# A change to a kernel

A Trainium2 kernel in Tile. Each change is traced through the code before it is run; then its result is given, and at the end why.

## The inputs

From the reference program:

~~~python
D_MODEL = 2048
BATCH = 1
SEQ = 256
DEPTH = 1
GRID_W = 64
CTX_LEN = 256
MLA_HEADS = 8
Q_LORA = 512
KV_LORA = 256
NOPE_DIM = 128
ROPE_DIM = 64
V_DIM = 128
QK_DIM = NOPE_DIM + ROPE_DIM
ROPE_THETA = 10000.0
Q_BLOCK = 128
CHUNK = 128
SGU_GROUPS = 8
SGU_WIDTH = 1024
SGU_GROUP_DIM = SGU_WIDTH // SGU_GROUPS
D_FF = ((8 * D_MODEL // 3 + 255) // 256) * 256
N_BRANCH = 2
N_MOD = 6
EPS = 1e-6
OFF_KVC = Q_LORA
OFF_U = OFF_KVC + KV_LORA + ROPE_DIM
OFF_V = OFF_U + SGU_WIDTH
OFF_GATE = OFF_V + SGU_WIDTH
IN_COLS = OFF_GATE + N_BRANCH * D_MODEL
kernel_name = "hybrid_mla_sgu_prefix_dit_block"
_first_inputs = setup_inputs
_narrow_inputs = setup_inputs
~~~

The reference program's inputs, by name, type and shape:

~~~text
x: float32 [1, 256, 2048]
c: float32 [1, 2048]
ctx: float32 [1, 256, 2048]
c_ctx: float32 [2048]
w_mod: float32 [1, 2048, 12288]
b_mod: float32 [1, 12288]
norm1_g: float32 [1, 2048]
w_in: float32 [1, 2048, 6976]
q_norm_g: float32 [1, 512]
kv_norm_g: float32 [1, 256]
w_uq: float32 [1, 512, 1536]
w_ukv: float32 [1, 256, 2048]
qk_norm_q: float32 [1, 192]
qk_norm_k: float32 [1, 192]
sgu_norm_g: float32 [1, 1024]
sgu_norm_b: float32 [1, 1024]
w_spatial: float32 [1, 8, 128, 128]
b_spatial: float32 [1, 8, 128]
w_br_attn: float32 [1, 1024, 2048]
w_br_sgu: float32 [1, 1024, 2048]
w_out: float32 [1, 2048, 2048]
norm2_g: float32 [1, 2048]
w_ffn_in: float32 [1, 2048, 11264]
w_ffn_out: float32 [1, 5632, 2048]
~~~

## The kernel

This version passes the check below.

~~~python
from contextlib import ExitStack, nullcontext
import numpy as np
import concourse.bass as bass
import concourse.tile as tile
from concourse import mybir
from concourse._compat import with_exitstack
F32 = mybir.dt.float32
F32R = mybir.dt.float32r
AF = mybir.ActivationFunctionType
ALU = mybir.AluOpType
P = 128
D = 2048
KT = D // P
SEQ = 256
CTX = 256
TOK = SEQ + CTX
GRID_W = 64
HEADS = 8
Q_LORA = 512
KV_LORA = 256
NOPE = 128
ROPE = 64
V_DIM = 128
QK_DIM = NOPE + ROPE
CHUNK = 128
GROUPS = 8
SGU_W = 1024
D_FF = 5632
FT = D_FF // P
EPS = 1e-6
OFF_KVC = Q_LORA
OFF_U = OFF_KVC + KV_LORA + ROPE
OFF_V = OFF_U + SGU_W
OFF_GATE = OFF_V + SGU_W
WCOLS = 2048
WHALF = 1024
RAW_BUFS = 7
W_BUFS = 4
GATE_RATE = 2.4
ATT_RATE = 2.6
SGU_RATE = 0.8
MOD_RATE = 1.3
KGROUPS = [list(range(0, 4)), list(range(4, 10)), list(range(10, 16))]
CTX_AT = 5
NATIVE = {0: (0,), 5: (0,), 6: (0,)}
NT_KV, NT_Q, NT_V, NT_U, NT_G = 3, 4, 8, 8, 32
NT_IN = NT_Q + NT_V + NT_U
RW_BMOD, RW_N2, RW_SG, RW_SB, RW_BSP = 0, 16, 20, 22, 24
PR_BMOD = 0
PR_N1 = 96
PR_N2 = PR_N1 + KT
PR_QN = PR_N2 + KT
PR_KVN = PR_QN + 4
PR_GQ = PR_KVN + 2
PR_GK = PR_GQ + 2
PR_END = PR_GK + 2
CST_END = 2 * P + 12 * 8 + 2 * SEQ + 2
def in_chunks():
    out = []
    for g, ks in enumerate(KGROUPS):
        c = max(1, (WCOLS // P) // len(ks))
        out += [(g, list(range(i, min(i + c, NT_IN)))) for i in range(0, NT_IN, c)]
    return out
@with_exitstack
def block_kernel(
    ctx: ExitStack,
    tc: tile.TileContext,
    xT: bass.AP,
    cxT: bass.AP,
    cT: bass.AP,
    prm_d: bass.AP,
    cst_d: bass.AP,
    wmod1: bass.AP,
    wmod2: bass.AP,
    win: bass.AP,
    wkv: bass.AP,
    wgate: bass.AP,
    wuq: bass.AP,
    wuk: bass.AP,
    wuv: bass.AP,
    wsp: bass.AP,
    rows: bass.AP,
    xN: bass.AP,
    wbrs: bass.AP,
    wbra: bass.AP,
    wout: bass.AP,
    wffi: bass.AP,
    wffo: bass.AP,
    out: bass.AP,
):
    nc = tc.nc
    V = nc.vector
    S = nc.scalar
    cp = ctx.enter_context(tc.tile_pool(name="cp", bufs=1))
    wp = ctx.enter_context(tc.tile_pool(name="wp", bufs=W_BUFS))
    gp = ctx.enter_context(tc.tile_pool(name="gp", bufs=66))
    sp = ctx.enter_context(tc.tile_pool(name="sp", bufs=8))
    dp = ctx.enter_context(tc.tile_pool(name="dp", bufs=1, space=bass.MemoryType.DRAM))
    pm = ctx.enter_context(tc.tile_pool(name="pm", bufs=4, space=bass.MemoryType.PSUM))
    pa = ctx.enter_context(tc.tile_pool(name="pa", bufs=4, space=bass.MemoryType.PSUM))
    cnt = [0]
    def uid():
        cnt[0] += 1
        return cnt[0]
    def slot(dt=F32):
        return gp.tile([P, 512], dt, tag="g", name=f"g{uid()}")
    def small(cols, name):
        return sp.tile([P, cols], F32, tag=name, name=f"{name}{uid()}")
    def mmbank():
        return pm.tile([P, 512], F32, tag="mm", name=f"mm{uid()}")
    def auxbank():
        return pa.tile([P, 512], F32, tag="aux", name=f"ax{uid()}")
    prm = cp.tile([P, PR_END], F32, name="prm")
    c_sb = cp.tile([P, KT, 2], F32, name="c_sb")
    cst = cp.tile([P, CST_END], F32, name="cst")
    nc.sync.dma_start(c_sb, cT)
    ones = cp.tile([P, P], F32, name="ones")
    V.memset(ones, 1.0)
    ident = cst[:, 0:P]
    perm = cst[:, P:2 * P]
    sel = cst[:, 2 * P:2 * P + 96].rearrange("p (a b) -> p a b", b=8)
    rcos = cst[:, 2 * P + 96:2 * P + 96 + SEQ]
    rsin = cst[:, 2 * P + 96 + SEQ:2 * P + 96 + 2 * SEQ]
    sel2 = cst[:, 2 * P + 96 + 2 * SEQ:CST_END]
    def load_act(src):
        out = []
        for p in range(KT // 2):
            t = slot()
            nc.sync.dma_start(t.rearrange("p (k t) -> p k t", k=2), src[p])
            out.append(t)
        return out
    xs = load_act(xT)
    nc.sync.dma_start(prm, prm_d)
    nc.sync.dma_start(cst, cst_d)
    def pcol(i):
        return prm[:, i:i + 1]
    sil = cp.tile([P, KT, 2], F32, name="sil")
    S.activation(sil, c_sb, AF.Silu)
    csp = cp.tile([P, KT * 4 + P], F32R, name="csp")
    V.memset(csp[:, KT * 4:].bitcast(F32), 0.0)
    cs4 = csp[:, 0:KT * 4].rearrange("p (k a b) -> p k a b", a=2, b=2)
    S.activation(cs4[:, :, :, 0], sil, AF.Copy)
    V.tensor_tensor(out=cs4[:, :, :, 1], in0=sil, in1=cs4[:, :, :, 0].bitcast(F32), op=ALU.subtract)
    b1p = cp.tile([P, KT], F32, name="b1p")
    V.tensor_scalar_add(b1p, prm[:, PR_BMOD + KT:PR_BMOD + 2 * KT], 1.0)
    eps = cp.tile([P, 1], F32, name="eps")
    V.memset(eps, EPS)
    class W:
        def __init__(self, src, ncols, split=True):
            self.raw = []
            self.parts = []
            for s in range(0, ncols, WHALF):
                n = min(WHALF, ncols - s)
                raw = wp.tile([P, WHALF], F32, tag="raw", name=f"raw{uid()}", bufs=RAW_BUFS)
                nc.sync.dma_start(raw[:, :n], src[P * s:P * (s + n)].rearrange("(p f) -> p f", p=P))
                self.raw.append(raw)
                if split:
                    hi = wp.tile([P, WHALF], F32R, tag="whi", name=f"whi{uid()}")
                    lo = wp.tile([P, WHALF], F32R, tag="wlo", name=f"wlo{uid()}")
                    S.activation(hi[:, :n], raw[:, :n], AF.Copy)
                    V.tensor_tensor(out=lo[:, :n], in0=raw[:, :n], in1=hi[:, :n].bitcast(F32), op=ALU.subtract)
                    self.parts.append((hi, lo))
        def cols(self, c0, n=P):
            hi, lo = self.parts[c0 // WHALF]
            c0 %= WHALF
            return hi[:, c0:c0 + n], lo[:, c0:c0 + n]
    def flat(ap, off, ncols):
        return ap[off:off + P * ncols]
    def mm(out, lhsT, rhs, start=True, stop=True):
        nc.tensor.matmul(out, lhsT, rhs, start=start, stop=stop)
    def mm3(out, a, b, start, stop):
        mm(out, a[0], b[0], start, False)
        mm(out, a[0], b[1], False, False)
        mm(out, a[1], b[0], False, stop)
    def mm_wide(ps, a, act, start, stop):
        if not stop:
            mm(ps, a[0], act, start, False)
            mm(ps[:, 0:256], a[1], act[:, 0:256], False, False)
        else:
            mm(ps[:, 0:256], a[1], act[:, 0:256], start, False)
            mm(ps, a[0], act, False, True)
    def row_bcast(i):
        t = slot()
        nc.sync.dma_start(t, rows[i:i + 1, :].to_broadcast([P, 512]))
        return t
    def split_to(dst_hi, dst_lo, src):
        S.activation(dst_hi, src, AF.Copy)
        V.tensor_tensor(out=dst_lo, in0=src, in1=dst_hi.bitcast(F32), op=ALU.subtract)
    def hilo(t):
        return t[:, 0:256], t[:, 256:512]
    def rsqrt(dst, var, n):
        pp = dst.shape[0]
        a = slot()[:pp, :n]
        b = slot()[:pp, :n]
        S.activation(a, var, AF.Sqrt)
        V.reciprocal(a, a)
        V.tensor_tensor(out=b, in0=var, in1=a, op=ALU.mult)
        V.scalar_tensor_tensor(out=b, in0=b, scalar=-0.5, in1=a, op0=ALU.mult, op1=ALU.mult)
        V.scalar_tensor_tensor(out=dst, in0=b, scalar=1.5, in1=a, op0=ALU.add, op1=ALU.mult)
    def rms_rstd(dst, ps, dim, n):
        v = slot()[:dst.shape[0], :n]
        V.tensor_scalar(out=v, in0=ps, scalar1=1.0 / dim, scalar2=EPS, op0=ALU.mult, op1=ALU.add)
        rsqrt(dst, v, n)
    rst = cp.tile([P, TOK], F32, name="rst")
    ssum = auxbank()
    def stats(tiles, off):
        for p in range(KT // 2):
            sq = slot()
            S.activation(sq, tiles[p], AF.Square)
            for k in range(2):
                i = 2 * p + k
                mm(ssum[:, off:off + 256], ones, sq[:, k * 256:(k + 1) * 256], i == 0, i == KT - 1)
        rms_rstd(rst[:, off:off + 256], ssum[:, off:off + 256], D, 256)
    stats(xs, 0)
    hs = {}
    hc = {}
    late = []
    def mod1_item(jp, native=()):
        ps = auxbank()
        for s in range(2):
            for half in range(2):
                w = W(flat(wmod1, ((2 * jp + s) * 2 + half) * P * WCOLS, WCOLS), WCOLS, split=s not in native)
                for i in range(8):
                    k = half * 8 + i
                    if s in native:
                        mm(ps[0:2, s * 256:(s + 1) * 256], sil[:, k, :],
                           w.raw[i // 4][:, (i % 4) * 256:(i % 4 + 1) * 256], k == 0, k == KT - 1)
                        continue
                    hi, lo = w.cols(i * 256, 256)
                    st = csp[:, 4 * k:4 * k + P]
                    mm(ps[:, s * 256:(s + 1) * 256], st, hi, k == 0, False)
                    mm(ps[:, s * 256:(s + 1) * 256], st, lo, False, k == KT - 1)
        e = slot()
        mp = auxbank()
        for s in range(2):
            r, sl = (2, ident) if s in native else (4, sel2)
            S.activation(e[0:r, s * 256:(s + 1) * 256], ps[0:r, s * 256:(s + 1) * 256], AF.Copy)
            for i in range(2 * s, 2 * s + 2):
                mm(mp[:, 2 * i:2 * i + 2], e[0:r, i * P:(i + 1) * P], sl[0:r, 0:2])
        m = small(8, "m1")
        def per_ch(c, i):
            return c[:, i + 2 * jp:i + 2 * jp + 2].unsqueeze(2).to_broadcast([P, 2, 2])
        sh = m[:, 0:4].rearrange("p (j s) -> p j s", j=2)
        sc = m[:, 4:8].rearrange("p (j s) -> p j s", j=2)
        V.tensor_tensor(out=sh, in0=mp[:, 0:4].rearrange("p (j s) -> p j s", j=2), in1=per_ch(prm, PR_BMOD), op=ALU.add)
        V.tensor_tensor(out=sc, in0=mp[:, 4:8].rearrange("p (j s) -> p j s", j=2), in1=per_ch(b1p, 0), op=ALU.add)
        V.tensor_tensor(out=sc, in0=sc, in1=per_ch(prm, PR_N1), op=ALU.mult)
        def apply(tiles, store, s):
            hh = slot()
            V.tensor_tensor(out=hh.rearrange("p (k t) -> p k t", k=2),
                            in0=tiles[jp].rearrange("p (k t) -> p k t", k=2),
                            in1=rst[:, s * 256:(s + 1) * 256].unsqueeze(1).to_broadcast([P, 2, 256]),
                            op=ALU.mult)
            for jj in range(2):
                v = hh[:, jj * 256:(jj + 1) * 256]
                S.activation(v, v, AF.Identity, bias=m[:, 2 * jj + s:2 * jj + s + 1],
                             scale=m[:, 4 + 2 * jj + s:5 + 2 * jj + s])
                t = slot(F32R)
                split_to(t[:, 0:256], t[:, 256:512], v)
                store[2 * jp + jj] = t
        apply(xs, hs, 0)
        late.append(lambda: apply(cxs, hc, 1))
        if cxs:
            late.pop()()
    sh2 = cp.tile([P, KT], F32, name="sh2")
    g1b, sc2b, g2b = [], [], []
    def mod2_items():
        for s in (1, 0, 2, 3):
            for b in range(2):
                acc = wp.tile([P, WHALF], F32, tag="acc", name=f"acc{uid()}", bufs=1)
                for k in range(KT):
                    w = W(flat(wmod2, ((s * 2 + b) * KT + k) * P * WHALF, WHALF), WHALF, split=False)
                    if k == 0:
                        V.tensor_scalar_mul(acc, w.raw[0], sil[:, k, 0:1])
                    else:
                        V.scalar_tensor_tensor(out=acc, in0=w.raw[0], scalar=sil[:, k, 0:1], in1=acc,
                                               op0=ALU.mult, op1=ALU.add)
                    if k < KT - 1:
                        yield
                if s == 1:
                    ps = auxbank()
                    for i in range(8):
                        mm(ps[:, i:i + 1], acc[:, i * P:(i + 1) * P], ones[:, 0:1])
                    c0 = PR_BMOD + 3 * KT + b * 8
                    V.tensor_tensor(out=sh2[:, b * 8:(b + 1) * 8], in0=ps[:, 0:8], in1=prm[:, c0:c0 + 8],
                                    op=ALU.add)
                    yield
                    continue
                for h in range(2):
                    bias = row_bcast(RW_BMOD + s * 4 + 2 * b + h)
                    ps = auxbank()
                    mm(ps, ones, acc[:, h * 512:(h + 1) * 512])
                    V.tensor_tensor(out=bias, in0=ps, in1=bias, op=ALU.add)
                    if s == 2:
                        n2 = row_bcast(RW_N2 + 2 * b + h)
                        V.scalar_tensor_tensor(out=bias, in0=bias, scalar=1.0, in1=n2, op0=ALU.add, op1=ALU.mult)
                    (g1b if s == 0 else sc2b if s == 2 else g2b).append(bias)
                yield
    bg = mod2_items()
    bg_state = [0.0, 0]
    def background(rate):
        bg_state[0] += rate
        while bg_state[0] >= 1.0:
            bg_state[0] -= 1.0
            if next(bg, 1) is None:
                bg_state[1] += 1
    def background_until(n):
        while bg_state[1] < n:
            if next(bg, 1) is not None:
                break
            bg_state[1] += 1
    def rotate(dst, t):
        ps = auxbank()
        mm(ps[:, 0:256], perm, t)
        u = slot()[:, 0:256]
        V.tensor_tensor(out=u, in0=ps[:, 0:256], in1=rsin, op=ALU.mult)
        V.tensor_tensor(out=dst, in0=t, in1=rcos, op=ALU.mult)
        V.tensor_tensor(out=dst, in0=dst, in1=u, op=ALU.add)
    qn, kvn = [], []
    kr_sq, krot = slot(), slot()
    def latents(acc_q, acc_kv):
        ps = auxbank()
        for i in range(2):
            sq = slot()
            S.activation(sq, acc_q[i], AF.Square)
            for k in range(2):
                mm(ps[:, 0:256], ones, sq[:, k * 256:(k + 1) * 256], i + k == 0, i + k == 2)
        rq0 = slot()
        rms_rstd(rq0[:, 0:256], ps[:, 0:256], Q_LORA, 256)
        for k in range(4):
            v = slot()[:, 0:256]
            V.scalar_tensor_tensor(out=v, in0=acc_q[k // 2][:, (k % 2) * 256:(k % 2 + 1) * 256],
                                   scalar=pcol(PR_QN + k), in1=rq0[:, 0:256], op0=ALU.mult, op1=ALU.mult)
            t = slot(F32R)
            split_to(t[:, 0:256], t[:, 256:512], v)
            qn.append(t)
        ps = auxbank()
        for k in range(2):
            sq = slot()
            S.activation(sq, acc_kv[k], AF.Square)
            mm(ps, ones, sq, k == 0, k == 1)
        rk0 = slot()
        rms_rstd(rk0, ps, KV_LORA, 512)
        for k in range(2):
            v = slot()
            V.scalar_tensor_tensor(out=v, in0=acc_kv[k], scalar=pcol(PR_KVN + k), in1=rk0,
                                   op0=ALU.mult, op1=ALU.mult)
            hi, lo = slot(F32R), slot(F32R)
            split_to(hi, lo, v)
            kvn.append((hi, lo))
        S.activation(kr_sq, acc_kv[2], AF.Square)
        kg = slot()
        V.tensor_scalar_mul(kg, acc_kv[2], pcol(PR_GK + 1))
        rotate(krot[:, 0:256], kg[:, 0:256])
        V.tensor_copy(krot[:, 256:512], kg[:, 256:512])
    acc = [slot() for _ in range(NT_IN // 2)]
    chunks = in_chunks()
    cxs = []
    ng = len(KGROUPS)
    done = [0]
    off = [0]
    def next_mod1():
        mod1_item(done[0], native=NATIVE.get(done[0], ()))
        done[0] += 1
        if done[0] == CTX_AT:
            cxs.extend(load_act(cxT))
            stats(cxs, 256)
            for f in late:
                f()
            late.clear()
    pcur = {}
    def in_chunk(g, ts):
        ks = KGROUPS[g]
        nk = len(ks)
        n = len(ts) * nk * P
        w = W(flat(win, off[0], n), n)
        off[0] += P * n
        for ti, t in enumerate(ts):
            i, h = divmod(t, 2)
            if h == 0:
                pcur[i] = mmbank()
            ps = pcur[i]
            for ki, k in enumerate(ks):
                mm3(ps[:, h * 256:(h + 1) * 256], w.cols((ti * nk + ki) * P), hilo(hs[k]),
                    ki == 0, ki == nk - 1)
            if h == 1 and g == 0:
                S.activation(acc[i], ps, AF.Copy)
            elif h == 1:
                V.tensor_tensor(out=acc[i], in0=ps, in1=acc[i], op=ALU.add)
    def kv_tile(t):
        w = W(flat(wkv, t * P * WCOLS, WCOLS), WCOLS)
        ps = mmbank()
        for src, o in ((hs, 0), (hc, 256)):
            for k in range(KT):
                mm3(ps[:, o:o + 256], w.cols(k * P), hilo(src[k]), k == 0, k == KT - 1)
        d = slot()
        S.activation(d, ps, AF.Copy)
        return d
    for _ in range(len(KGROUPS[0]) // 2):
        next_mod1()
    for g in range(ng):
        mine = [ts for gg, ts in chunks if gg == g]
        before = done[0]
        nxt = len(KGROUPS[g + 1]) // 2 if g + 1 < ng else 0
        for ci, ts in enumerate(mine):
            if g == ng - 1 and ts[0] >= NT_Q and not qn:
                latents(acc[0:2], [kv_tile(t) for t in range(NT_KV)])
            in_chunk(g, ts)
            while done[0] - before < (ci + 1) * nxt // len(mine):
                next_mod1()
    acc_v = [acc[2 + i] for i in range(4)]
    acc_u = [acc[6 + i] for i in range(4)]
    gates = []
    def gate_items():
        for i in range(NT_G // 2):
            d = slot()
            for h in range(2):
                ps = mmbank()
                w = W(flat(wgate, (2 * i + h) * P * WCOLS, WCOLS), WCOLS)
                for k in range(KT):
                    mm_wide(ps, w.cols(k * P), hs[k], k == 0, k == KT - 1)
                v = d[:, h * 256:(h + 1) * 256]
                S.activation(v, ps[:, 256:512], AF.Copy)
                V.tensor_tensor(out=v, in0=ps[:, 0:256], in1=v, op=ALU.add)
                if h == 1:
                    S.activation(d, d, AF.Sigmoid)
                    gates.append(d)
                yield
    gi = gate_items()
    def gate(n, rate):
        for _ in range(n):
            if next(gi, 1) is None:
                background(rate)
    qss = auxbank()
    qnope = []
    qrot = []
    qsq = []
    for c in range(3):
        w = W(flat(wuq, c * P * WCOLS, WCOLS), WCOLS)
        for i in range(2):
            ps = mmbank()
            for h in range(2):
                for k in range(4):
                    mm3(ps[:, h * 256:(h + 1) * 256], w.cols(((2 * i + h) * 4 + k) * P), hilo(qn[k]),
                        k == 0, k == 3)
            sq = slot()
            S.activation(sq, ps, AF.Square)
            qsq.append(sq)
            d = slot()
            if c < 2:
                S.activation(d, ps, AF.Copy, scale=pcol(PR_GQ))
                qnope.append(d)
            else:
                S.activation(d, ps, AF.Copy, scale=pcol(PR_GQ + 1))
                r = slot()
                for h in range(2):
                    rotate(r[:, h * 256:(h + 1) * 256], d[:, h * 256:(h + 1) * 256])
                    qrot.append(r[:, h * 256:(h + 1) * 256])
        gate(1, GATE_RATE)
    rqs = []
    for qt in range(2):
        for t in range(12):
            mm(qss[:, qt * 8:qt * 8 + 8], qsq[t // 2][:, (t % 2) * 256 + qt * P:(t % 2) * 256 + (qt + 1) * P],
               sel[:, t], t == 0, t == 11)
    rq = cp.tile([P, 16], F32, name="rq")
    rms_rstd(rq, qss[:, 0:16], QK_DIM, 16)
    nrq = cp.tile([P, 16], F32, name="nrq")
    V.tensor_scalar_mul(rq, rq, QK_DIM ** -0.5)
    V.tensor_scalar_mul(nrq, rq, -1.0)
    gate(2, GATE_RATE)
    kss = auxbank()
    mm(kss[0:8, :], ones[0:ROPE, 0:8], kr_sq[0:ROPE, :], True, False)
    kn = []
    w = W(flat(wuk, 0, WCOLS), WCOLS)
    for h in range(HEADS):
        ps = mmbank()
        for half in range(1):
            for k in range(2):
                mm3(ps, w.cols((h * 2 + k) * P), kvn[k], k == 0, k == 1)
        sq = slot()
        S.activation(sq, ps, AF.Square)
        d = slot()
        S.activation(d, ps, AF.Copy, scale=pcol(PR_GK))
        kn.append(d)
        mm(kss[0:8, :], sel[:, h], sq, False, h == HEADS - 1)
    rk = slot()
    rms_rstd(rk[0:8, :], kss[0:8, :], QK_DIM, 512)
    rk_d = dp.tile([HEADS, TOK], F32, name="rk_d")
    nc.gpsimd.dma_start(rk_d, rk[0:8, :])
    vals = []
    w = W(flat(wuv, 0, WCOLS), WCOLS)
    for tt in range(4):
        for half in range(2):
            ps = mmbank()
            for k in range(2):
                a = (kvn[k][0][:, tt * P:(tt + 1) * P], kvn[k][1][:, tt * P:(tt + 1) * P])
                mm3(ps, a, w.cols(k * 1024 + half * 512, 512), k == 0, k == 1)
            d = slot()
            S.activation(d, ps, AF.Copy)
            vals.append(d)
    ao = []
    for h in range(HEADS):
        rkb = slot()
        nc.gpsimd.dma_start(rkb, rk_d[h:h + 1, :].to_broadcast([P, 512]))
        r0 = (h % 2) * ROPE
        pts = []
        for qt in range(2):
            ps = auxbank()
            mm(ps, qnope[h // 2][:, (h % 2) * 256 + qt * P:(h % 2) * 256 + (qt + 1) * P], kn[h], True, False)
            mm(ps, qrot[h // 2][r0:r0 + ROPE, qt * P:(qt + 1) * P], krot[r0:r0 + ROPE, :], False, True)
            t = slot()
            mx = small(1, "mx")
            V.tensor_tensor_reduce(out=t, in0=ps, in1=rkb, scale=1.0, scalar=-3.0e38,
                                   op0=ALU.mult, op1=ALU.max, accum_out=mx)
            col = qt * 8 + h
            nb = small(1, "nb")
            V.tensor_tensor(out=nb, in0=mx, in1=nrq[:, col:col + 1], op=ALU.mult)
            sm = small(1, "sm")
            S.activation(t, t, AF.Exp, bias=nb, scale=rq[:, col:col + 1], accum_out=sm)
            V.reciprocal(sm, sm)
            V.tensor_scalar_mul(t, t, sm)
            tp = auxbank()
            for k in range(4):
                nc.tensor.transpose(tp[:, k * P:(k + 1) * P], t[:, k * P:(k + 1) * P], ident)
            pt = slot()
            S.activation(pt, tp, AF.Copy)
            pts.append(pt)
        ops = auxbank()
        for qt in range(2):
            for k in range(4):
                mm(ops[:, qt * P:(qt + 1) * P], vals[k * 2 + h // 4][:, (h % 4) * P:(h % 4 + 1) * P],
                   pts[qt][:, k * P:(k + 1) * P], k == 0, k == 3)
        t = slot(F32R)
        split_to(t[:, 0:256], t[:, 256:512], ops[:, 0:256])
        ao.append(t)
        gate(2, ATT_RATE)
    sw = [slot() for _ in range(2)]
    for i in range(2):
        nc.sync.dma_start(sw[i], wsp[i])
    sb = [row_bcast(RW_BSP + i) for i in range(2)]
    sg = [row_bcast(RW_SG + i) for i in range(4)]
    for i in range(4):
        S.activation(acc_v[i], acc_v[i], AF.Gelu)
    for i in range(4):
        S.activation(acc_u[i], acc_u[i], AF.Gelu)
    gate(5, SGU_RATE)
    vn = []
    for n in range(2):
        st = small(12, "bst")
        nat = []
        for half in range(2):
            ps = auxbank()
            for i in range(4):
                j = half * 4 + i
                nc.tensor.transpose(ps[:, i * P:(i + 1) * P],
                                    acc_v[j // 2][:, (j % 2) * 256 + n * P:(j % 2) * 256 + (n + 1) * P], ident)
            d = slot()
            S.activation(d, ps, AF.Copy)
            V.bn_stats(out=st[:, half * 6:(half + 1) * 6], in_=d)
            nat.append(d)
        mv = small(2, "bag")
        V.bn_aggr(out=mv, in_=st.rearrange("p (a b) -> p a b", b=6))
        va = small(1, "bva")
        V.tensor_scalar_add(va, mv[:, 1:2], EPS)
        rs = small(1, "brs")
        rsqrt(rs, va, 1)
        for half in range(2):
            d = nat[half]
            V.tensor_scalar(out=d, in0=d, scalar1=mv[:, 0:1], scalar2=rs, op0=ALU.subtract, op1=ALU.mult)
            V.tensor_tensor(out=d, in0=d, in1=sg[half], op=ALU.mult)
            V.tensor_tensor(out=d, in0=d, in1=sg[2 + half], op=ALU.add)
        vn.append(nat)
    sgo = []
    gate(6, SGU_RATE)
    for g in range(GROUPS):
        ps = auxbank()
        for n in range(2):
            mm(ps[:, n * P:(n + 1) * P], vn[n][g // 4][:, (g % 4) * P:(g % 4 + 1) * P],
               sw[g // 4][:, (g % 4) * P:(g % 4 + 1) * P])
        v = slot()[:, 0:256]
        V.tensor_tensor(out=v.rearrange("p (n t) -> p n t", n=2),
                        in0=ps[:, 0:256].rearrange("p (n t) -> p n t", n=2),
                        in1=sb[g // 4][:, (g % 4) * P:(g % 4 + 1) * P].unsqueeze(1).to_broadcast([P, 2, P]),
                        op=ALU.add)
        V.tensor_tensor(out=v, in0=v, in1=acc_u[g // 2][:, (g % 2) * 256:(g % 2 + 1) * 256], op=ALU.mult)
        t = slot(F32R)
        split_to(t[:, 0:256], t[:, 256:512], v)
        sgo.append(t)
    gate_a, gate_b = gates[:8], gates[8:]
    for i in range(8):
        w = W(flat(wbrs, i * P * WCOLS, WCOLS), WCOLS)
        ps = mmbank()
        for j in range(2):
            for k in range(8):
                mm3(ps[:, j * 256:(j + 1) * 256], w.cols((j * 8 + k) * P), hilo(sgo[k]), k == 0, k == 7)
        V.tensor_tensor(out=gate_b[i], in0=ps, in1=gate_b[i], op=ALU.mult)
        background(MOD_RATE)
    xn = [[slot() for _ in range(4)] for _ in range(2)]
    for tt in range(2):
        for cb in range(4):
            nc.sync.dma_start(xn[tt][cb], xN[tt * P:(tt + 1) * P, cb * 512:(cb + 1) * 512])
    mg = []
    for i in range(8):
        w = W(flat(wbra, i * P * WCOLS, WCOLS), WCOLS)
        ps = mmbank()
        for j in range(2):
            for k in range(8):
                mm3(ps[:, j * 256:(j + 1) * 256], w.cols((j * 8 + k) * P), hilo(ao[k]), k == 0, k == 7)
        V.tensor_tensor(out=gate_a[i], in0=ps, in1=gate_a[i], op=ALU.mult)
        V.tensor_tensor(out=gate_a[i], in0=gate_a[i], in1=gate_b[i], op=ALU.add)
        for j in range(2):
            t = slot(F32R)
            split_to(t[:, 0:256], t[:, 256:512], gate_a[i][:, j * 256:(j + 1) * 256])
            mg.append(t)
        background(MOD_RATE)
    def project(src, w_d, cb, nk, rate):
        ps = [mmbank(), mmbank()]
        for c in range(nk // 4):
            w = W(flat(w_d, (cb * (nk // 4) + c) * P * WCOLS, WCOLS), WCOLS)
            order = [(i, tt) for i in range(4) for tt in range(2)]
            if c == nk // 4 - 1:
                order.sort(key=lambda o: o[1])
            for i, tt in order:
                k = c * 4 + i
                a = (src[k][:, tt * P:(tt + 1) * P], src[k][:, 256 + tt * P:256 + (tt + 1) * P])
                mm3(ps[tt], a, w.cols(i * 512, 512), k == 0, k == nk - 1)
            background(rate)
        return ps
    ss = cp.tile([P, 2, 4], F32, name="ss")
    xg = [[None] * 4, [None] * 4]
    def scaled(cb, tt):
        xg[tt][cb] = slot()
        V.tensor_tensor(out=xg[tt][cb], in0=xn[tt][cb], in1=sc2b[cb], op=ALU.mult)
    for cb in range(4):
        if cb == 3:
            background_until(96)
            for i in range(3):
                for tt in range(2):
                    scaled(i, tt)
            warm = small(1, "warm")
            S.activation(warm, ss[:, 1, 2:3], AF.Sqrt)
        ps = project(mg, wout, cb, KT, MOD_RATE if cb < 3 else 0.0)
        for tt in range(2):
            t = slot()
            V.tensor_tensor(out=t, in0=ps[tt], in1=g1b[cb], op=ALU.mult)
            xv = xn[tt][cb]
            V.tensor_tensor(out=xv, in0=t, in1=xv, op=ALU.add)
            S.activation(t, xv, AF.Square, accum_out=ss[:, tt, cb:cb + 1])
    dg = []
    for tt in range(2):
        s2 = small(1, "s2")
        V.tensor_reduce(out=s2, in_=ss[:, tt, :], op=ALU.add, axis=mybir.AxisListType.X)
        r2 = small(1, "r2")
        rms_rstd(r2, s2, D, 1)
        d = sp.tile([P, P], F32, tag="dg", name=f"dg{uid()}", bufs=2)
        V.tensor_scalar_mul(d, ident, r2)
        dg.append(d)
        scaled(3, tt)
    h2 = []
    for kp in range(KT // 2):
        ps = auxbank()
        for jj in range(2):
            k = 2 * kp + jj
            pv = ps[:, jj * 256:(jj + 1) * 256]
            for tt in range(2):
                mm(pv[:, tt * P:(tt + 1) * P], xg[tt][k // 4][:, (k % 4) * P:(k % 4 + 1) * P], dg[tt])
            t = slot(F32R)
            S.activation(t[:, 0:256], pv, AF.Identity, bias=sh2[:, k:k + 1])
            lo = V.scalar_tensor_tensor(out=t[:, 256:512], in0=pv, scalar=sh2[:, k:k + 1],
                                        in1=t[:, 0:256].bitcast(F32), op0=ALU.add, op1=ALU.subtract)
            if k == 5:
                hold = lo
            h2.append(t)
    hid = []
    for f in range(FT):
        v = slot()
        for s in range(2):
            ps = mmbank()
            with tc.issue_after(hold.ins) if 2 * f + s == 1 else nullcontext():
                w = W(flat(wffi, (2 * f + s) * P * WCOLS, WCOLS), WCOLS)
            for k in range(KT):
                mm_wide(ps, w.cols(k * P), h2[k], k == 0, k == KT - 1)
            d = v[:, s * 256:(s + 1) * 256]
            S.activation(d, ps[:, 256:512], AF.Copy)
            V.tensor_tensor(out=d, in0=ps[:, 0:256], in1=d, op=ALU.add)
        S.activation(v[:, 0:256], v[:, 0:256], AF.Silu)
        V.tensor_tensor(out=v[:, 0:256], in0=v[:, 256:512], in1=v[:, 0:256], op=ALU.mult)
        t = slot(F32R)
        split_to(t[:, 0:256], t[:, 256:512], v[:, 0:256])
        hid.append(t)
    for cb in range(4):
        ps = project(hid, wffo, cb, FT, 1.45)
        background_until(96 + 16 * (cb // 2 + 1))
        for tt in range(2):
            t = slot()
            for h in range(0, 512, 256):
                V.tensor_tensor(out=t[:, h:h + 256], in0=ps[tt][:, h:h + 256], in1=g2b[cb][:, h:h + 256], op=ALU.mult)
                V.tensor_tensor(out=t[:, h:h + 256], in0=t[:, h:h + 256], in1=xn[tt][cb][:, h:h + 256], op=ALU.add)
                nc.sync.dma_start(out[tt * P:(tt + 1) * P, cb * 512 + h:cb * 512 + h + 256], t[:, h:h + 256])
def _chunk(a):
    a = a.reshape(P, -1)
    return [np.ascontiguousarray(a[:, i:i + WHALF]).reshape(-1) for i in range(0, a.shape[1], WHALF)]
def _nat(w):
    K, N = w.shape
    a = w.reshape(K // 512, 4, P, N // 512, 512)
    return np.concatenate([
        x for n in range(N // 512) for k in range(K // 512) for x in _chunk(a[k, :, :, n].transpose(1, 0, 2))])
def _pack(w, ktiles, groups):
    K, N = w.shape
    a = w.reshape(K // P, P, N // P, P)
    return np.concatenate([
        x for g in groups for x in _chunk(a[:, :, g][ktiles].transpose(1, 2, 0, 3))])
def _layout(inp):
    f = np.float32
    inp = {k: np.asarray(v) for k, v in inp.items()}
    o = {}
    def actT(a):
        return np.ascontiguousarray(a.T.reshape(KT // 2, 2, P, a.shape[0]).transpose(0, 2, 1, 3))
    o["xT"] = actT(inp["x"][0])
    o["cxT"] = actT(inp["ctx"][0])
    cc = np.stack([inp["c"][0], inp["c_ctx"]], axis=-1)
    o["cT"] = np.ascontiguousarray(cc.reshape(KT, P, 2).transpose(1, 0, 2))
    def cols(v):
        return v.reshape(-1, P).T
    gq, gk = inp["qk_norm_q"][0], inp["qk_norm_k"][0]
    o["prm"] = np.ascontiguousarray(np.concatenate([
        cols(inp["b_mod"][0]), cols(inp["norm1_g"][0]), cols(inp["norm2_g"][0]),
        cols(inp["q_norm_g"][0]), cols(inp["kv_norm_g"][0]),
        cols(gq[:NOPE]), cols(np.tile(gq[NOPE:], 2)),
        cols(gk[:NOPE]), cols(np.tile(gk[NOPE:], 2))], axis=1))
    q = ROPE // 4
    perm = np.zeros((P, P), f)
    for p in range(P):
        b, r = divmod(p, 2 * q)
        perm[b * 2 * q + (r + q) % (2 * q), p] = 1.0
    sel = np.zeros((P, 12, 8), f)
    for h in range(HEADS):
        sel[:, h, h] = 1.0
    for r in range(4):
        sel[:ROPE, 8 + r, 2 * r] = 1.0
        sel[ROPE:, 8 + r, 2 * r + 1] = 1.0
    sel2 = np.zeros((P, 2), f)
    sel2[0:2, 0] = 1.0
    sel2[2:4, 1] = 1.0
    n = np.arange(SEQ)
    nf = ROPE // 4
    freqs = (f(10000.0) ** (-np.arange(nf, dtype=f) / f(nf))).astype(f)
    row = (n // GRID_W).astype(f)[:, None] * freqs[None, :]
    col = (n % GRID_W).astype(f)[:, None] * freqs[None, :]
    cosb, sinb = [], []
    for ang in (row, col):
        c, s = np.cos(ang).astype(f).T, np.sin(ang).astype(f).T
        cosb += [c, c]
        sinb += [-s, s]
    cosb = np.concatenate(cosb * 2, axis=0)
    sinb = np.concatenate(sinb * 2, axis=0)
    o["cst"] = np.ascontiguousarray(np.concatenate([
        np.eye(P, dtype=f), perm, sel.reshape(P, 96), cosb, sinb, sel2], axis=1).astype(f))
    wm = inp["w_mod"][0]
    allk = list(range(KT))
    w1 = wm[:, :2 * D].reshape(2, 8, P, 2, KT // 2, 256)
    o["wmod1"] = np.concatenate([
        x for j in range(KT // 2) for s in range(2) for h in range(2)
        for x in _chunk(w1[h, :, :, s, j].transpose(1, 0, 2))])
    w2 = wm[:, 2 * D:].reshape(KT, P, 4, 2, WHALF)
    o["wmod2"] = np.ascontiguousarray(w2.transpose(2, 3, 0, 1, 4)).reshape(-1)
    wi = inp["w_in"][0]
    kr = wi[:, OFF_KVC + KV_LORA:OFF_U]
    kv = np.concatenate([wi[:, OFF_KVC:OFF_KVC + KV_LORA], kr, kr], axis=1)
    o["wkv"] = _pack(kv, allk, [[t] for t in range(NT_KV)])
    o["wgate"] = _pack(np.ascontiguousarray(wi[:, OFF_GATE:]), allk, [[t] for t in range(NT_G)])
    a = np.concatenate([wi[:, :OFF_KVC], wi[:, OFF_V:OFF_GATE], wi[:, OFF_U:OFF_V]], axis=1)
    a = a.reshape(KT, P, NT_IN, P)
    o["win"] = np.concatenate([
        x for g, ts in in_chunks() for x in _chunk(a[KGROUPS[g]][:, :, ts].transpose(1, 2, 0, 3))])
    wq = inp["w_uq"][0].reshape(Q_LORA, HEADS, QK_DIM)
    wq = np.concatenate([wq[:, :, :NOPE].reshape(Q_LORA, -1), wq[:, :, NOPE:].reshape(Q_LORA, -1)], axis=1)
    o["wuq"] = _pack(wq, list(range(4)), [list(range(4 * c, 4 * c + 4)) for c in range(3)])
    wk = inp["w_ukv"][0].reshape(KV_LORA, HEADS, NOPE + V_DIM)
    o["wuk"] = _pack(wk[:, :, :NOPE].reshape(KV_LORA, -1), [0, 1], [list(range(8))])
    o["wuv"] = np.concatenate(_chunk(wk[:, :, NOPE:].reshape(2, P, HEADS * V_DIM).transpose(1, 0, 2)))
    ws = inp["w_spatial"][0].transpose(2, 0, 1)
    o["wsp"] = np.ascontiguousarray(ws.reshape(P, 2, 512).transpose(1, 0, 2))
    o["rows"] = np.ascontiguousarray(np.concatenate([
        inp["b_mod"][0][2 * D:], inp["norm2_g"][0], inp["sgu_norm_g"][0], inp["sgu_norm_b"][0],
        inp["b_spatial"][0].reshape(-1)]).reshape(-1, 512))
    o["xN"] = np.ascontiguousarray(inp["x"][0])
    pairs = [[2 * i, 2 * i + 1] for i in range(8)]
    o["wbrs"] = _pack(inp["w_br_sgu"][0], list(range(8)), pairs)
    o["wbra"] = _pack(inp["w_br_attn"][0], list(range(8)), pairs)
    o["wout"] = _nat(inp["w_out"][0])
    o["wffi"] = _pack(inp["w_ffn_in"][0], allk, [[s * FT + t] for t in range(FT) for s in range(2)])
    o["wffo"] = _nat(inp["w_ffn_out"][0])
    return o
_INS = ["xT", "cxT", "cT", "prm", "cst", "wmod1", "wmod2", "win", "wkv", "wgate", "wuq", "wuk", "wuv", "wsp", "rows", "xN",
        "wbrs", "wbra", "wout", "wffi", "wffo"]
def kernel(**inputs):
    import numpy as _np
    import concourse.bacc as _bacc
    import concourse.tile as _tile
    from concourse import mybir as _mybir
    from concourse.bass_utils import run_bass_kernel_spmd as _run
    laid = _layout(inputs)
    nc = _bacc.Bacc("TRN2", target_bir_lowering=False, num_devices=1)
    arrays, args = {}, []
    for name in _INS:
        a = _np.ascontiguousarray(laid[name])
        arrays[f"in_{name}_dram"] = a
        args.append(nc.dram_tensor(f"in_{name}_dram", a.shape, _mybir.dt.from_np(a.dtype), kind="ExternalInput").ap())
    args.append(nc.dram_tensor("out_0_dram", (SEQ, D), _mybir.dt.from_np(_np.dtype("float32")),
                               kind="ExternalOutput").ap())
    with _tile.TileContext(nc) as tc:
        block_kernel(tc, *args)
    r = _run(nc, [arrays], core_ids=[0])
    return r.results[0]["out_0_dram"].reshape(1, SEQ, D)
~~~

## The check

Each version is built for the chip and then run in the instruction-level simulator with its race detector on. The run must end, and the outputs must be finite and agree with the reference within bounds. A version can fail by a data race, a semaphore race, a deadlock, NaN or inf, wrong values, a read of memory that it has not written, or a refusal by the build. The simulator fills memory that was never written with NaN and refuses most reads of bytes that still belong to an earlier tile. Tile gives a tile its slot at its first write; tiles of one tag take their slots in the order in which the code first writes them, while other ready work may be reordered; a deadlock over slots is found when the kernel is built. The race detector takes semaphore waits and drains, with what follows from them, as order. Queue order serves between TensorE's matmuls and transposes, except in the row-tile case below; on another engine it does not order a compute instruction's write after an earlier compute instruction's read, whatever the distance. It also counts as data races, when nothing orders them, two engines on one PSUM bank and 32-partition quadrant, reads included; two matmuls from different row tiles of one tiling mode into one bank and quadrant; and two Pool instructions in which different Q7 cores both read or both write the same 16 partitions, the cores being counted from each operand's start partition. A wait on an engine's compute instruction covers its earlier compute instructions. Most reads of SBUF or PSUM bytes last written under another tensor's name are refused, padding included.

## Change 1, to the kernel above

~~~diff
--- before.py
+++ after.py
@@ -35,6 +35,7 @@
 WCOLS = 2048
 WHALF = 1024
 RAW_BUFS = 7
+PM_BUFS = 3
 W_BUFS = 4
 GATE_RATE = 2.4
 ATT_RATE = 2.6
@@ -96,8 +97,8 @@
     gp = ctx.enter_context(tc.tile_pool(name="gp", bufs=66))
     sp = ctx.enter_context(tc.tile_pool(name="sp", bufs=8))
     dp = ctx.enter_context(tc.tile_pool(name="dp", bufs=1, space=bass.MemoryType.DRAM))
-    pm = ctx.enter_context(tc.tile_pool(name="pm", bufs=4, space=bass.MemoryType.PSUM))
-    pa = ctx.enter_context(tc.tile_pool(name="pa", bufs=4, space=bass.MemoryType.PSUM))
+    pm = ctx.enter_context(tc.tile_pool(name="pm", bufs=PM_BUFS, space=bass.MemoryType.PSUM))
+    pa = ctx.enter_context(tc.tile_pool(name="pa", bufs=8 - PM_BUFS, space=bass.MemoryType.PSUM))
     cnt = [0]
     def uid():
         cnt[0] += 1
~~~

### Trace

1. The diff in order.
 - Hunk 1 adds the module constant `PM_BUFS = 3`, an integer that touches no buffer.
 - Hunk 2 opens pool `pm` (tag `mm`) with 3 slots instead of 4, and pool `pa` (tag `aux`) with `8 - PM_BUFS` = 5 instead of 4. Shapes, indices and instructions stay the same.

2. Space. Each `mmbank()` and `auxbank()` tile is `[P, 512]` F32, which is 2048 bytes per partition, one bank. 3 + 5 = 8 banks, and 8 × 2 KiB = 16 KiB per partition, exactly what the Trainium skill's PSUM page gives. No third PSUM pool exists. `PM_BUFS` is read inside `block_kernel` after the module has defined it. The space question closes.

3. Does any stretch of code hold more than three `mm` tiles? `in_chunks()` gives c = 16 // 4 = 4 for group 0 and 16 // 6 = 2 for groups 1 and 2, over `NT_IN` = 20.
 - Group 0, first chunk, ts = 0..3: t=0 sets `pcur[0]`, t=1 ends it with `S.activation(acc[i], ps, AF.Copy)`; t=2 sets `pcur[1]`, t=3 ends it.
 - Middle, group 1, ts = 10, 11: `pcur[5]` opens and is added into `acc[5]`.
 - Last, ts = 18, 19: `pcur[9]` likewise.
 Every chunk starts on an even t and has even length, so one tile is live. The old object kept in `pcur` has no later access.

4. `latents(acc[0:2], [kv_tile(t) ...])` runs between chunks at ts[0] = 4. Each `kv_tile` fills one bank and copies it to `d` before returning: one live. `gate_items` yields only after both halves of `ps` have been read: one live, even inside attention. The uq, uk and uv loops, `wbrs`, `wbra` and the FFN input loop each read `ps` before the next `mmbank()`: one live.

5. `project` takes `ps = [mmbank(), mmbank()]`, two live. Could the next call starve with three slots?
 - cb=0 takes slots A and B.
 - cb=1 writes its ps[0] into free slot C; its ps[1], first written by the second (i, tt) pair, needs A or B back. A is returned by `V.tensor_tensor(out=t, in0=ps[tt], in1=g1b[cb], ...)` of cb=0, earlier in the code and independent of cb=1.
 - cb=3 is the same, with `scaled` and `warm` ahead of it, neither touching `mm`.
 - In the last loop the readers of `ps[tt]` need `g2b[cb]`, built at the latest by `background_until(96 + 16 * (cb // 2 + 1))` before them, from `acc`, `ones`, a `row_bcast` tile and aux tiles. No `mm` tile is requested in that path.
 The peak is two, below three.

6. Can a cycle run across tags, say `mm` held while `g` (66) waits? `g`, `raw`, `whi` and `wlo` counts are unchanged, and their tiles are first written in code order. At the earliest unissued instruction, every earlier access is already issued, so only tiles live in code order hold slots. Those are at most 2 of 3 for `mm`. The edge of `tc.issue_after(hold.ins)` points to an earlier instruction (k == 5 of the h2 loop), whose `ps` is aux and is filled from `xg` and `dg`; it does not depend on the FFN banks. No cycle forms.

7. The aux side only grows. `ssum` stays live through five `mod1_item` calls, each with `ps` and `mp`: three. In attention, `ps` and then `tp` or `ops`, with one more from background, fit in four already. A fifth slot cannot starve these.

8. Does a new bank mapping break accumulation bits? The PSUM page of the Trainium skill says a first matmul clears bits over the whole bank in the quadrants written. In `project` the interleaved tt=0 and tt=1 groups are two tiles, hence two banks. Within one bank, `in_chunk` finishes half 0 before half 1 starts. `mm_wide` begins with a start matmul over all 512 columns. No group relies on a bank's old contents.

9. Is reuse ordered? A later `mm` tile overwrites a bank once read by S or V. Tile releases the slot after all accessors and emits the waits. Row tiles: the `qrot` matmuls at r0 = 0 and 64 belong to different heads' aux tiles; reuse of a bank between them passes through the `tensor_tensor_reduce` read, so a wait separates them. Reads such as `e[0:r]` and `kss[0:8]` cover only written rows, whatever the bank.

10. Weighing. No fault was found. The riskiest access is the first matmul into ps[1] of the next `project`, closed by the earlier V read `in0=ps[tt]` that frees a bank. The cost should be only less overlap; the forecast is a pass.

Verdict before the run: it passes the check (chance of passing: 96 in 100).

### Result

The version deadlocked.

~~~text
DeadlockException: Deadlock detected!
Tile g2161_12000 (needed by I-12001, InstActivation from kernel.py::188) is waiting for a slot of tag 'g' of pool 'gp' (bufs=66); all of that tag's slots are held by g1213_6372, g1214_6373, g1215_6374, g1216_6375, g1217_6376, g1218_6377, g1219_6378, g1220_6379, g1467_7718, g1468_7723, g1470_7729, g1471_7734, g1473_7740, g1474_7745, g1476_7751, g1477_7756, g1479_7762, g1480_7767, g1482_7773, g1483_7778, g1485_7784, g1486_7789, g1488_7795, g1489_7800, g1505_7900, g1521_8000, g1537_8100, g1553_8200, g1569_8300, g1585_8400, g1601_8500, g1617_8600, g1633_8700, g1649_8800, g1665_8900, g1681_9000, g1 [cut]
Tile mm2186_12151 (needed by I-12164, InstMatmult from kernel.py::171) is waiting for a slot of tag 'mm' of pool 'pm' (bufs=3); all of that tag's slots are held by mm2163_12004, mm2170_12051, mm2179_12104.
Tile whi2205_12249 (needed by I-12251, InstActivation from kernel.py::161) is waiting for a slot of tag 'whi' of pool 'wp' (bufs=4); all of that tag's slots are held by whi2188_12154, whi2191_12160, whi2197_12207, whi2200_12213.
Tile raw2229_12373 (needed by I-12374, InstDMACopy from kernel.py::156) is waiting for a slot of tag 'raw' of pool 'wp' (bufs=7); all of that tag's slots are held by raw2204_12247, raw2207_12253, raw2211_12286, raw2214_12292, raw2219_12328, raw2222_12334, raw2226_12367.
If the tiles on a line above must be live at the same time, raise bufs= for their tag or give some of them another tag.
  line 813, in kernel: with _tile.TileContext(nc) as tc:
~~~

## Trying a fix

By the uids, `g2161` is the split tile `t` of `f` = 41 in the FFN input loop. All 66 `g` slots are held: 8 `xn` (`g1213` to `g1220`), 16 `h2` (`g1467` to `g1489`), and, recounted because the list is cut, likely 41 `hid` tiles and `v`. `t` needs a 67th. Only the last `h2` readers, the matmuls of `f` = 43, can free one. With four banks TensorE could run ahead through `f` = 42 and 43. `PM_BUFS = 3` leaves only `mm2163`, `mm2170` and `mm2179`; `mm2186`, the fourth, waits, and their readers need `v` of `f` = 42, queued behind `t`. The `whi` and `raw` lines follow. The code-order peak is at `t` of `f` = 42: 8 + 16 + 42 + 1 + 1 = 68. The repair supplies 68 slots, keeps the 3/5 split, and pays with one 4 KiB `raw` slot.

~~~diff
--- before.py
+++ after.py
@@ -35,5 +35,5 @@
 WCOLS = 2048
 WHALF = 1024
-RAW_BUFS = 7
+RAW_BUFS = 6
 PM_BUFS = 3
 W_BUFS = 4
@@ -95,5 +95,5 @@
     cp = ctx.enter_context(tc.tile_pool(name="cp", bufs=1))
     wp = ctx.enter_context(tc.tile_pool(name="wp", bufs=W_BUFS))
-    gp = ctx.enter_context(tc.tile_pool(name="gp", bufs=66))
+    gp = ctx.enter_context(tc.tile_pool(name="gp", bufs=68))
     sp = ctx.enter_context(tc.tile_pool(name="sp", bufs=8))
     dp = ctx.enter_context(tc.tile_pool(name="dp", bufs=1, space=bass.MemoryType.DRAM))
~~~

With 68 slots, `t` of `f` = 41 and 42 fit without run-ahead. At `f` = 43 the `h2` readers precede `t` in code and need two banks. Two more 2 KiB `g` slots equal the one 4 KiB `raw` slot given up, so SBUF use stays the same. Six `raw` slots still exceed the two that one `W` can hold. The risk is an earlier place that leaned on seven `raw` slots; none is seen, so a pass is likely. Chance of passing: 93 in 100.

The patched version passed the check.

The run confirms that 68 `g` slots and six `raw` slots build and pass with the 3/5 bank split kept; the patched version was not run on a chip. The patch cures the fault for the check and gives up one `raw` slot of load-ahead. One correction: of "their readers need `v` of `f` = 42", only two banks' readers do; the third bank's needs `v` of `f` = 43. The printed list shows 36 holders, 12 of them `hid` tiles; that the 30 left out are the other 29 `hid` tiles and `v` of `f` = 41 is inferred from the code.

## Why change 1 failed

A tag needs at least as many slots as its tiles live in code order, unless instructions that run ahead can free enough of those slots in time. Tile gives slots at first write, in code order within a tag. Such run-ahead therefore has to manage with the slots of the other tags it uses.

Before the change the four `pm` banks protected the FFN input loop. The two `ps = mmbank()` tiles of each of the last two trips could all be filled before any of them was evacuated, so the `h2` slots came free although 66 was below the code-order need.

On a chip. The build stops while the instructions are being ordered, so no program exists and nothing reaches a chip.

The trace in hindsight. Step 6 went wrong: "At the earliest unissued instruction, every earlier access is already issued, so only tiles live in code order hold slots. Those are at most 2 of 3 for `mm`." It assumed that the `g` tiles live in code order fit in 66, because the count was "unchanged". They were never added up, so the earliest unissued instruction could itself be the stuck one. At that point three `mm` tiles of later code, `mm2163`, `mm2170` and `mm2179`, held all three slots, so "No cycle forms" is false as well.

Step 4's "one live" for the FFN input loop and step 5's "The peak is two, below three" hold for code order only; with 66 `g` slots the schedule needed four `mm` banks filled ahead. `FT = D_FF // P` = 44, `KT` = 16, the `xn` list and `bufs=66` are all printed. Step 10's "The cost should be only less overlap" rested on the same gap. The patched version passes with three banks, which bears out that the `g` count was what had been left unchecked.

To carry over. When a change takes slots from one tag, add up the live tiles of the other tags wherever its tiles are used. If one exceeds its `bufs` in code order, count how many tiles of the reduced tag must be filled ahead before the readers that release the full tag are done.
